# A change to a kernel

A Trainium2 kernel in Tile. Each change is traced through the code before it is run; then its result is given, and at the end why.

## The inputs

From the reference program:

~~~python
D_MODEL = 1024
BATCH = 1
SEQ = 2048
DEPTH = 1
DEC_BATCH = 8
DEC_SEQ = 4
PAST_LEN = 16384
PAGE_SIZE = 128
MIX_WIDTH = 2 * D_MODEL
SSD_WIDTH = MIX_WIDTH // 2
SSD_HEAD_DIM = 64
SSD_HEADS = SSD_WIDTH // SSD_HEAD_DIM
SSD_GROUPS = 2
SSD_STATE = 128
SSD_CONV_DIM = SSD_WIDTH + 2 * SSD_GROUPS * SSD_STATE
GDN_WIDTH = MIX_WIDTH - SSD_WIDTH
GDN_HEAD_DIM = 128
GDN_HEADS = GDN_WIDTH // GDN_HEAD_DIM
GDN_KEY_WIDTH = GDN_HEADS * GDN_HEAD_DIM
GDN_CONV_DIM = 2 * GDN_KEY_WIDTH + GDN_WIDTH
CONV_K = 4
CHUNK = 64
NORM_EPS = 1e-6
ADA_DIM = 3 * D_MODEL
IN_SIZES = (SSD_WIDTH, SSD_CONV_DIM, SSD_HEADS, GDN_WIDTH, GDN_CONV_DIM, GDN_HEADS, GDN_HEADS)
IN_DIM = sum(IN_SIZES)
kernel_name = "hymba_ssd_gdn_adaln_step"
_first_inputs = setup_inputs
_narrow_inputs = setup_inputs
~~~

The reference program's inputs, by name, type and shape:

~~~text
x_prompt: float32 [1, 2048, 1024]
x_sample: float32 [8, 4, 1024]
state_ssd_conv: float32 [1, 8, 3, 1536]
state_ssm: float32 [1, 8, 16, 64, 128]
state_gdn_conv: float32 [1, 8, 3, 3072]
state_gdn: float32 [1, 8, 8, 128, 128]
c_prompt: float32 [1, 1024]
c_sample: float32 [8, 1024]
norm_w: float32 [1, 1024]
w_ada: float32 [1, 1024, 3072]
b_ada: float32 [1, 3072]
w_in: float32 [1, 1024, 6688]
ssd_conv_w: float32 [1, 4, 1536]
ssd_conv_b: float32 [1, 1536]
ssd_dt_bias: float32 [1, 16]
ssd_a_log: float32 [1, 16]
ssd_d: float32 [1, 16]
ssd_norm_w: float32 [1, 1024]
gdn_conv_w: float32 [1, 4, 3072]
gdn_dt_bias: float32 [1, 8]
gdn_a_log: float32 [1, 8]
gdn_norm_w: float32 [1, 128]
w_out: float32 [1, 2048, 1024]
final_norm_w: float32 [1024]
~~~

## The kernel

This version passes the check below. Parts that the changes do not touch are left out, as marked.

~~~python
from contextlib import ExitStack, contextmanager
import concourse.bass as bass
import concourse.tile as tile
from concourse import mybir
from concourse._compat import with_exitstack
F32 = mybir.dt.float32
F32R = mybir.dt.float32r
AF = mybir.ActivationFunctionType
ALU = mybir.AluOpType
X = mybir.AxisListType.X
P = 128
DM = 1024
SEQ = 2048
KD = 8
T = 512
NPC = SEQ // T
NC = T // P
NS = 32
SP = 3
NB = 8
PK = 4
NH = 4
EPS = 1e-6
NT = 36
def _bc(ap, shape):
    while len(ap.shape) < len(shape):
        ap = ap.unsqueeze(len(ap.shape))
    return ap.to_broadcast(shape)
# ... lines 29 to 34 left out
):
# ... lines 36 to 38 left out
    def nm(t):
        cnt[0] += 1
        return f"{t}_{cnt[0]}"
    def mk(pool, shape, tag, dt=F32):
        return pool.tile(shape, dt, tag=tag, name=nm(tag))
    const = ctx.enter_context(tc.tile_pool(name="const", bufs=1))
    dram = ctx.enter_context(tc.tile_pool(name="dram", bufs=1, space=bass.MemoryType.DRAM))
    ph1 = ctx.enter_context(ExitStack())
    pools = {}
    def psum_pools(stack, sizes, **kw):
        for tag, n in sizes.items():
            pools[tag] = stack.enter_context(
                tc.tile_pool(name=nm("ps" + tag), bufs=n, space=bass.MemoryType.PSUM, **kw))
    psum_pools(ph1, dict(ip=3, bk=3, ch=1, o=1))
    def psum(tag):
        return pools[tag].tile([P, 512], F32, tag=tag, name=nm("p" + tag))
    mixd = dram.tile([SEQ + NS, 2 * DM], F32, name="mixd")
    gated = dram.tile([9, DM], F32, name="gated")
    zsd = dram.tile([NS, 2 * DM], F32, name="zsd")
    cs = const.tile([P, 360], F32, name="cs")
# ... lines 59 to 66 left out
    vec = const.tile([P, 220], F32, name="vec")
# ... lines 68 to 71 left out
    ct = const.tile([P, KD, 9], F32, name="ct")
    nc.sync.dma_start(ct[:], c_t)
    rw = const.tile([P, 64], F32, name="rw")
    nc.sync.dma_start(rw[:], rows.partition_broadcast(P))
    ones = const.tile([P, P], F32, name="ones")
    g.memset(ones[:], 1.0)
    mhalf = const.tile([P, 8], F32, name="mhalf")
    g.memset(mhalf[:], -0.5)
    def rsq(out, in_):
        n = in_.shape[0]
        g.tensor_tensor(out, in_, mhalf[0:n, 0:in_.shape[1]], ALU.pow)
    cw = const.tile([P, NT, 4], F32, name="cw")
    cb = const.tile([P, NT], F32, name="cb")
    v.tensor_scalar(cw[:], vec[:, 40:184].rearrange("p (t k) -> p t k", k=4), 0.5, None, ALU.mult)
    v.tensor_scalar(cb[:], vec[:, 184:220], 0.5, None, ALU.mult)
    gbias = rw[:, 0:24]
    dskip = rw[:, 48:64]
    nega = const.tile([P, 24], F32, name="nega")
    s.activation(nega[:], rw[:, 24:48], AF.Exp)
    v.tensor_scalar(nega[:], nega[:], -1.0, None, ALU.mult)
    mod = const.tile([P, KD, 9], F32, name="mod")
    s1 = const.tile([P, KD, 9], F32, name="s1")
    hw = ph1.enter_context(tc.tile_pool(name="hw", bufs=1))
    wp = ph1.enter_context(tc.tile_pool(name="wp", bufs=NH))
    xr = ph1.enter_context(tc.tile_pool(name="xr", bufs=3))
    keep = ph1.enter_context(tc.tile_pool(name="keep", bufs=1))
    b1 = ph1.enter_context(tc.tile_pool(name="b1", bufs=1))
    b2 = ph1.enter_context(tc.tile_pool(name="b2", bufs=2))
    pt2 = ph1.enter_context(tc.tile_pool(name="pt2", bufs=2))
    b4 = ph1.enter_context(tc.tile_pool(name="b4", bufs=5))
    trp = ph1.enter_context(tc.tile_pool(name="trp", bufs=4))
    cvp = ph1.enter_context(tc.tile_pool(name="cvp", bufs=6))
    events = []
    def at(tau, f):
        events.append((tau, len(events), f))
    marks = {}
    now = [0.0]
    def mark(e, ins):
        marks.setdefault(e, []).append((now[0], ins))
        return ins
    @contextmanager
    def hold(*engs, lag=0.0):
        with ExitStack() as st:
            for e in engs:
                old = [i for t, i in marks.get(e, ()) if t <= now[0] - lag]
                if old:
                    st.enter_context(tc.issue_after(old[-1].ins))
            yield
    th9 = keep.tile([P, KD, 9], F32, name="th9")
    sc = keep.tile([P, KD, 9], F32, name="sc")
# ... lines 122 to 124 left out
    ADA = ("kT", "vs", "qd", "kd", "A", "U")
# ... lines 126 to 141 left out
    def ada_shift(hb):
        ada_cols(hb, mod[:, hb * 4:hb * 4 + 4, :])
    def ada_scale(hb):
        ks = slice(hb * 4, hb * 4 + 4)
        ada_cols(2 + hb, s1[:, ks, :])
        v.scalar_tensor_tensor(s1[:, ks, :], s1[:, ks, :], 1.0, _bc(nw[:, ks], [P, 4, 9]), ALU.add, ALU.mult)
    def ada_gate(j):
        pa = []
        def part(k0):
# ... lines 151 to 156 left out
            if k0 == KD - 2:
                brow = mk(b2, [P, NC, P], "E")[:].rearrange("p c t -> p (c t)")[0:9]
                nc.sync.dma_start(brow, b_gate[j * 512:(j + 1) * 512].partition_broadcast(9))
                rowt = mk(trp, [P, T], "tr")[0:9]
                v.tensor_tensor(rowt, pa[0][0:9, :], brow, ALU.add)
                nc.sync.dma_start(gated[:, j * 512:(j + 1) * 512], rowt)
        return part
    hhi = hw.tile([P, KD, T + NS], F32R, name="hhi")
    hlo = hw.tile([P, KD, T + NS], F32R, name="hlo")
    wghi = keep.tile([P, KD, 32], F32R, name="wghi")
    wglo = keep.tile([P, KD, 32], F32R, name="wglo")
    halo = keep.tile([P, NT, 3], F32, name="halo")
    g.memset(halo[:], 0.0)
    sraw = dram.tile([P, NT, NS], F32, name="sraw")
    sg = keep.tile([P, 8, P], F32, name="sg")
    g.memset(sg[:], 0.0)
    hs = keep.tile([P, 2, 512], F32, name="hs")
    g.memset(hs[:], 0.0)
    dtx = keep.tile([P, 8, 64], F32, name="dtx")
    dt2 = keep.tile([P, 8, 64], F32, name="dt2")
    p1x = keep.tile([P, 8, 64], F32, name="p1x")
    p2x = keep.tile([P, 8, 64], F32, name="p2x")
    for t in (dtx, dt2, p1x, p2x):
        g.memset(t[:], 0.0)
    lid = keep.tile([P, 8, 32], F32, name="lid")
    lgt = mk(b1, [P, 8, 32], "tl")
    g.memset(lid[:], 1.0)
    g.memset(lgt[:], 1.0)
    for q in range(4):
        for t, base in ((lid, -q), (lgt, -q - 1)):
            tq = t[32 * q:32 * q + 32]
            g.affine_select(tq, tq, pattern=[[-4, 8], [1, 32]], compare_op=ALU.is_ge, fill=0.0, base=base,
                            channel_multiplier=0)
    g.tensor_tensor(lid[:], lid[:], lgt[:], ALU.subtract)
    def split(hi, lo, src):
        s.copy(hi, src)
        v.tensor_tensor(lo, src, hi, ALU.subtract)
    def rstd(ssq, n, scale):
        w = ssq.shape[1]
        m = mk(b2, [P, NC], "m1")[0:n, 0:w]
        v.tensor_scalar(m, ssq, scale, EPS, ALU.mult, ALU.add)
        r = mk(b2, [P, NC], "r1")[0:n, 0:w]
        rsq(r, m)
        return r
    def load_wg():
        wg = mk(xr, [P, T], "xin")[:, 0:KD * 32].rearrange("p (k c) -> p k c", k=KD)
        nc.sync.dma_start(wg, w_gate)
        split(wghi[:], wglo[:], wg)
    def row_stats(src, n, ss, pool, tag):
        sh = mk(b2, [P, 2], "ssq2")
        xs = []
        for i in range(2):
            xt = mk(pool, [P, T], tag)
            nc.sync.dma_start(xt[0:n], src[:, i * 512:(i + 1) * 512])
            jk = mk(b1, [P, 512], "xsq", mybir.dt.bfloat16)
            s.activation(jk[0:n], xt[0:n], AF.Square, accum_out=sh[0:n, i:i + 1])
            xs.append(xt)
        v.tensor_tensor(ss, sh[0:n, 0:1], sh[0:n, 1:2], ALU.add)
        return xs
    stats = {}
    def stat_tile(p, tt, pool, tag):
        if tt == 0:
            stats[p] = mk(b1, [P, NC], "xss")
        t0 = p * T + tt * P
        row_stats(x_p[t0:t0 + P], P, stats[p][:, tt:tt + 1], pool, tag)
    def stat_row(p):
        r = rstd(stats[p][:], P, 1.0 / DM)
        dg = mk(b2, [P, NC, P], "E")
        for c in range(NC):
            v.tensor_scalar(dg[:, c, :], ident, r[:, c:c + 1], None, ALU.mult)
        pr = psum("bk")
        pe.matmul(pr[:], ones[:], dg[:].rearrange("p c t -> p (c t)"), start=True, stop=True)
        rb = mk(b1, [P, T], "sq")
        s.copy(rb[:], pr[:])
        stats[p] = rb
    xks = {}
    def stat_first():
        pr = psum("bk")
        for k in range(KD):
            xks[k] = xk = (mk(cvp, [P, T], "cv") if k < 6 else mk(b1, [P, T], ("xD", "xdt")[k - 6]))[:]
            nc.sync.dma_start(xk, x_pT[:, k, 0:T])
            sq_ = mk(b2, [P, NC, P], "EL"[k % 2])[:].rearrange("p c t -> p (c t)")
            s.activation(sq_, xk, AF.Square)
            for c in range(NC):
                pe.matmul(pr[:, c:c + 1], sq_[:, c * P:(c + 1) * P], ones[:, 0:1], start=(k == 0 and c == 0),
                          stop=(k == KD - 1), skip_group_check=True)
        stats[0] = mk(b1, [P, NC], "xss")
        v.tensor_copy(stats[0][:], pr[:, 0:NC])
    def h_load(p, k):
        if p:
            xks[k] = mk(trp, [P, T], "tr")[:]
            nc.sync.dma_start(xks[k], x_pT[:, k, p * T:(p + 1) * T])
        (g if p and k < PK else v).tensor_tensor(xks[k], xks[k], stats[p][:], ALU.mult)
    def h_make(p, k):
        xk = xks.pop(k)
        s.activation(hhi[:, k, 0:T], xk, AF.Identity, bias=mod[:, k, 0:1], scale=s1[:, k, 0:1])
        v.tensor_scalar(xk, xk, s1[:, k, 0:1], mod[:, k, 0:1], ALU.mult, ALU.add)
        v.tensor_tensor(hlo[:, k, 0:T], xk, hhi[:, k, 0:T], ALU.subtract)
    def h_sample():
        ss = mk(b2, [P, 1], "ssq")[0:NS]
# ... lines 257 to 271 left out
    def gate_set(n, m, raw, tril, allones):
        def t(tag, w=24):
            return mk(b1, [P, w, m], f"g{m}_" + tag)[0:n]
# ... lines 275 to 292 left out
        v.tensor_tensor(e, e, ln, ALU.mult)
        sp = mk(b2 if m > 1 else const, [P, 24, m], f"g{m}_sp")[0:n]
        v.scalar_tensor_tensor(sp, u, 0.0, e, ALU.max, ALU.add)
        be = mk(b2 if m > 1 else const, [P, 8, m], f"g{m}_be")[0:n]
        s.activation(be, rt[:, 24:32, :], AF.Tanh, scale=0.5)
        v.tensor_scalar(be, be, 0.5, 0.5, ALU.mult, ALU.add)
# ... lines 299 to 305 left out
        pe.matmul(pc[0:n, 128:128 + w24], allones, agf, start=True, stop=True)
        gc = mk(b2 if m > 1 else const, [P, 24, m], f"g{m}_gc")[0:n]
        gcf = gc.rearrange("p h c -> p (h c)")
        v.tensor_copy(gcf, pc[0:n, 0:w24])
        ec = mk(b2 if m > 1 else const, [P, 24, m], f"g{m}_ec")[0:n]
        s.activation(ec, gc, AF.Exp)
        ed = mk(b2 if m > 1 else const, [P, 24, m], f"g{m}_ed")[0:n]
        edf = ed.rearrange("p h c -> p (h c)")
        v.tensor_tensor(edf, pc[0:n, 128:128 + w24], gcf, ALU.subtract)
        s.activation(ed, ed, AF.Exp)
        nec = mk(b2 if m > 1 else const, [P, 8, m], f"g{m}_nec")[0:n]
        v.tensor_scalar(nec, ec[:, 16:24, :], -1.0, None, ALU.mult)
        d = dict(n=n, m=m, sp=sp, be=be, gc=gc, ec=ec, ed=ed, nec=nec, ag=ag)
        if m > 1:
            et = mk(b2 if m > 1 else const, [P, 24, m], f"g{m}_et")[0:n]
            s.activation(et.rearrange("p h c -> p (h c)"), pc[0:n, 128:128 + w24], AF.Exp)
            d["et"] = et
# ... lines 323 to 327 left out
        rd = dram.tile([w24, n], F32, name=nm("rowsd"))
# ... lines 329 to 331 left out
    def gates(p):
        n = T + (NS if p == SP else 0)
        gr = mk(b1, [P, T], "sq")[0:32]
        grs = mk(b1, [P, NS], "grs")[0:32]
        nh = 2 if p == SP else 1
        w = n // nh
        for q in range(2):
            if q == 0 or p == SP:
                pg = psum("bk")
                i = 0
            c0 = q * w if p == SP else 0
            for k in (range(KD) if p == SP else range(q * 4, q * 4 + 4)):
                for a, b in ((wghi, hhi), (wghi, hlo), (wglo, hhi)):
                    pe.matmul(pg[0:32, 0:w], a[:, k, :], b[:, k, c0:c0 + w], start=(i == 0), stop=(i == 3 * KD - 1))
                    i += 1
            if i == 3 * KD:
                wq = min(w, T - c0)
                s.copy(gr[:, c0:c0 + wq], pg[0:32, 0:wq])
                if wq < w:
                    s.copy(grs, pg[0:32, wq:w])
            yield
        pt = psum("bk")
        for c in range(NC):
            pe.transpose(pt[:, c * 32:(c + 1) * 32], gr[:, c * P:(c + 1) * P], ident[0:32, 0:32])
        if p == SP:
            pe.transpose(pt[0:NS, 128:160], grs, ident[0:32, 0:32])
        raw = mk(b1, [P, NC + 1, 32], "g_raw")
        v.tensor_copy(raw[:, 0:NC], pt[:, 0:NC * 32].rearrange("p (c h) -> p c h", h=32))
        if p == SP:
            v.tensor_copy(raw[0:NS, NC, :], pt[0:NS, 128:160])
        state["raw"] = raw
        for d in gate_set(P, NC, raw[:, 0:NC, :], tri, ones[:]):
            if d:
                state[p] = d
            yield
    def gates_s():
        raw = state["raw"]
        for d in gate_set(NS, 1, raw[0:NS, NC:NC + 1, :], tri_s, blk_s):
            if d:
                state["s"] = d
            else:
                yield
        yield
        d = state["s"]
        agb = mk(b1, [P, 24, NB], "gs_agb")[0:NS]
        v.tensor_tensor(agb, _bc(d["ag"][:, :, 0], [NS, 24, NB]), bm_s.unsqueeze(1).to_broadcast([NS, 24, NB]),
                        ALU.mult)
        pc = psum("bk")
        pe.matmul(pc[:, 0:24 * NB], ones[0:NS, :], agb.rearrange("p h b -> p (h b)"), start=True, stop=True)
        et = const.tile([P, 24, NB], F32, name="gs_et")
        s.activation(et[:].rearrange("p h b -> p (h b)"), pc[:, 0:24 * NB], AF.Exp)
        d["et"] = et
        yield
    zw = {}
    n = 0
    for pr in range(4):
        zw["z", pr] = n
        n += 2
        for i in range(2):
            zw["g", pr * 2 + i] = n
            n += 3
        if pr % 2 == 1:
            zw["s", pr // 2] = n
            n += 10
    halves = []
    wt = {}
    def want(i0):
        for j in range(i0, min(i0 + NH, len(halves))):
# ... lines 400 to 404 left out
            if two:
                src = w_in[n:n + 2, :, hf * 2:hf * 2 + 2, :].rearrange("t p k c -> p t k c")
                mark("SP", nc.sync.dma_start(raw[:].rearrange("p (t k c) -> p t k c", t=2, k=2), src))
            else:
                mark("SP", nc.sync.dma_start(rv, w_in[n][:, hf * 4:hf * 4 + 4, :]))
            hi = mk(wp, [P, 4, P], "whi", F32R)
# ... lines 411 to 414 left out
    def halo_terms(t0, n):
        hc = mk(b2, [P, 6, 3], "hc")
        tm = mk(b2, [P, 6, 2], "hct")
        h, w = halo[:, t0:t0 + n, :], cw[:, t0:t0 + n, :]
        g.tensor_tensor(hc[:, 0:n, :], h, _bc(w[:, :, 0], [P, n, 3]), ALU.mult)
        g.tensor_tensor(tm[:, 0:n, :], h[:, :, 1:3], _bc(w[:, :, 1], [P, n, 2]), ALU.mult)
        g.tensor_tensor(hc[:, 0:n, 0:2], hc[:, 0:n, 0:2], tm[:, 0:n, :], ALU.add)
        g.tensor_tensor(tm[:, 0:n, 0:1], h[:, :, 2:3], _bc(w[:, :, 2], [P, n, 1]), ALU.mult)
        g.tensor_tensor(hc[:, 0:n, 0:1], hc[:, 0:n, 0:1], tm[:, 0:n, 0:1], ALU.add)
        return hc
    fills = []
    def fill(tau, parts):
        d = {}
        fills.append((tau, parts, d))
        return d
    def conv_tile(tau, n, p, ci, hc, dst):
        d = fill(tau, [(n, 0, False), (n, 1, False)])
        def mm(pp, hf, cols, i):
            hi, lo = wt[d["i0"] + hf]
            for k in range(4):
                kk = hf * 4 + k
                for a, b in ((hi, hhi), (hi, hlo), (lo, hhi)):
                    pe.matmul(pp, a[:, k, :], b[:, kk, cols], start=(i == 0), stop=(i == 23))
                    i += 1
        def conv(pp, c0, w, u, tail, hcv):
            s.activation(u[:, c0:c0 + w], pp[:, 0:w], AF.Identity, bias=cb[:, ci:ci + 1], scale=cw[:, ci, 3:4])
            for k in range(3):
                dd = 3 - k
                v.scalar_tensor_tensor(u[:, c0 + dd:c0 + w], pp[:, 0:w - dd], cw[:, ci, k:k + 1],
                                       u[:, c0 + dd:c0 + w], ALU.mult, ALU.add)
                if tail is not None:
                    v.scalar_tensor_tensor(u[:, c0:c0 + dd], tail[:, 3 - dd:3], cw[:, ci, k:k + 1],
                                           u[:, c0:c0 + dd], ALU.mult, ALU.add)
            if c0 == 0:
                v.tensor_tensor(u[:, 0:3], u[:, 0:3], hcv, ALU.add)
            if c0 + w == T:
                v.tensor_copy(halo[:, ci, :], pp[:, w - 3:w])
            s.activation(pp[:, 0:w], u[:, c0:c0 + w], AF.Tanh)
            mark("DVE", v.scalar_tensor_tensor(u[:, c0:c0 + w], pp[:, 0:w], 1.0, u[:, c0:c0 + w], ALU.add, ALU.mult))
        def q0():
            want(d["i0"])
            d["pp"] = pp = psum("ip")
            if p != SP:
                mm(pp[:], 0, slice(0, T), 0)
                return
            nb = (T + NS) // 2
            mm(pp[:, 0:nb], 0, slice(0, nb), 0)
            mm(pp[:, 0:nb], 1, slice(0, nb), 12)
            d["u"] = u = dst()
            d["tail"] = tail = mk(b2, [P, 3], "tail")
            s.copy(tail[:], pp[:, nb - 3:nb])
            conv(pp, 0, nb, u, None, hc())
        def q1():
            if p != SP:
                want(d["i0"] + 1)
                mm(d["pp"][:], 1, slice(0, T), 12)
                conv(d["pp"], 0, T, dst(), None, hc())
                return
            nb = (T + NS) // 2
            w = T - nb
            pp = psum("ip")
            mm(pp[:, 0:nb], 0, slice(nb, 2 * nb), 0)
            mm(pp[:, 0:nb], 1, slice(nb, 2 * nb), 12)
            sr = mk(b2, [P, NS], "sr")
            s.copy(sr[:], pp[:, w:nb])
            nc.sync.dma_start(sraw[:, ci, :], sr[:])
            conv(pp, nb, w, d["u"], d["tail"], None)
        at(tau, q0)
        at(tau + 1, q1)
    def z_pair(tau, n, p, mcol, done):
        d = fill(tau, [(n, j, True) for j in range(4)])
        def quantum(j):
            want(d["i0"] + j)
            ws = [w[:].rearrange("p (t k) c -> p t k c", t=2) for w in wt[d["i0"] + j]]
            for bk in range(2):
                if j == 0:
                    d[bk] = psum("ip")
                for k in range(2 * j, 2 * j + 2):
                    for i in range(2):
                        c = bk * 2 + i
                        cols = slice(c * P, (c + 1) * P)
                        zmm(d[bk][:, i * 256:(i + 1) * 256], k, cols, ws, i == 0)
            if p == SP:
                if j == 0:
                    d["s"] = psum("bk")
                for k in range(2 * j, 2 * j + 2):
                    zmm(d["s"][0:NS, 0:256], k, slice(T, T + NS), ws, True)
            if j == 3:
                zt = mk(b4, [P, NC, 256], "z")
                for bk in range(2):
                    zf = zt[:, bk * 2:bk * 2 + 2, :].rearrange("p a b -> p (a b)")
                    s.activation(zf, d[bk][:], AF.Tanh, scale=0.5)
                    v.scalar_tensor_tensor(zf, zf, 1.0, d[bk][:], ALU.add, ALU.mult)
                if p == SP:
                    zs_ = mk(trp, [P, T], "tr")[0:NS, 0:256]
                    s.activation(zs_, d["s"][0:NS, 0:256], AF.Tanh, scale=0.5)
                    v.scalar_tensor_tensor(zs_, zs_, 1.0, d["s"][0:NS, 0:256], ALU.add, ALU.mult)
                    nc.sync.dma_start(zsd[:, mcol:mcol + 256], zs_)
                done(zt)
        def zmm(out, k, cols, ws, first):
            for e, (a, b) in enumerate(((hhi, 0), (hhi, 1), (hlo, 0))):
                pe.matmul(out.rearrange("p (t c) -> p t c", t=2), a[:, k, cols], ws[b][:, :, k % 2, :],
                          start=(first and k == 0 and e == 0), stop=(k == KD - 1 and e == 2), skip_group_check=True)
        for j in range(4):
            at(tau + j, lambda j=j: quantum(j))
    def gdn_pair(p, pr, so, zq, e, dch):
        st = dict()
        h0 = 2 * pr
        G = lambda: state[p]
        def pair_tile(tag):
            st[tag] = mk(pt2, [P, 8, P], tag)
            return st[tag]
        def kdst(b):
            if b == 0:
                pair_tile("kT")
            return st["kT"][:, b * 4:b * 4 + 4, :].rearrange("p c t -> p (c t)")
        def tdst(name, b):
            st[name, b] = mk(trp, [P, T], "tr")
            return st[name, b][:]
        def kT(b, c):
            return st["kT"][:, b * 4 + c, :]
        tiles_ = []
        for b, j in ((0, 1), (0, 0), (1, 1), (1, 0), (0, 2), (1, 2)):
            dst = (lambda b=b: kdst(b)) if j == 1 else (lambda b=b, j=j: tdst("qkv"[j], b))
            tiles_.append((zw["g", h0 + b] + j, 3 * (h0 + b) + j, lambda b=b, j=j: st["hc"][:, 3 * b + j, :], dst))
        def get_hc():
            st["hc"] = halo_terms(6 * pr, 6)
        at(so - 1, get_hc)
        z_pair(zq, zw["z", pr], p, DM + pr * 256, lambda zt: st.update(z=zt))
        for i, (n, ci, hc, dst) in enumerate(tiles_):
            conv_tile(so + 2 * i, n, p, ci, hc, dst)
        def e_load(b):
            st["E", b] = eb = mk(b2, [P, NC, P], "E")
            hh = 16 + h0 + b
            with hold("SP"):
                nc.sync.dma_start(eb[:].rearrange("p c t -> p (c t)"),
                                  G()["rd"][hh * NC:(hh + 1) * NC, :].rearrange("c t -> (c t)").partition_broadcast(P))
        def e_make(b):
            eb = st["E", b]
            hh = 16 + h0 + b
            if b == 0:
                pair_tile("qd")
            with hold("ACT"):
                s.activation(st["qd"][:, b * 4:b * 4 + 4, :], eb[:], AF.Exp)
            g.tensor_tensor(eb[:], eb[:], _bc(G()["gc"][:, hh, :], [P, NC, P]), ALU.subtract)
            g.affine_select(eb[:], eb[:], pattern=[[0, NC], [1, P]], compare_op=ALU.is_ge, fill=-1e30, base=0,
                            channel_multiplier=-1)
            s.activation(eb[:], eb[:], AF.Exp)
        for b in range(2):
            at(so + (8.3 if pr == 0 else 4.2) + 0.8 * b, lambda b=b: e_load(b))
            at(so + (9.9 if pr == 0 else 6.2) + b * 1.1, lambda b=b: e_make(b))
        def turn(src):
            pt = psum("bk")
            for c in range(NC):
                pe.transpose(pt[:, c * P:(c + 1) * P], src[:, c * P:(c + 1) * P], ident)
            return pt
        def squares(pt, n2, b):
            for c in range(NC):
                jk = mk(b1, [P, P], "njk", mybir.dt.bfloat16)
                s.activation(jk[:], pt[:, c * P:(c + 1) * P], AF.Square, accum_out=n2[:, b * NC + c:b * NC + c + 1])
        def trk(b):
            if b == 0:
                pair_tile("kd")
                st["nk"] = mk(b2, [P, 8], "nk")
            pt = turn(st["kT"][:, b * 4:b * 4 + 4, :].rearrange("p c t -> p (c t)"))
            squares(pt, st["nk"], b)
            v.tensor_tensor(st["kd"][:, b * 4:b * 4 + 4, :], pt[:].rearrange("p (c t) -> p c t", c=NC),
                            _bc(G()["ed"][:, 16 + h0 + b, :], [P, NC, P]), ALU.mult)
            if b == 1:
                nk = st["nk"]
                v.tensor_scalar(nk[:], nk[:], EPS, None, ALU.add)
                ri = mk(b2, [P, 8], "ri")
                rsq(ri[:], nk[:])
                rk = mk(b2, [P, 8], "rk")
                g.tensor_tensor(rk[:], nk[:], ri[:], ALU.mult)
                cj = mk(b2, [P, 8], "cj")
                g.tensor_tensor(cj[:], ri[:], ri[:], ALU.mult)
                g.tensor_tensor(cj[:].rearrange("p (b c) -> p b c", b=2), cj[:].rearrange("p (b c) -> p b c", b=2),
                                G()["be"][:, h0:h0 + 2, :], ALU.mult)
                ncj = mk(b2, [P, 8], "ncj")
                g.tensor_scalar(ncj[:], cj[:], -1.0, None, ALU.mult)
                st.update(rk=rk, cj=cj, ncj=ncj)
        def trq(b):
            if b == 0:
                st["nq"] = mk(b2, [P, 8], "nq")
            pt = turn(st["q", b])
            squares(pt, st["nq"], b)
            if b == 1:
                nq = st["nq"]
                v.tensor_scalar(nq[:], nq[:], EPS, None, ALU.add)
                ri = mk(b2, [P, 8], "ri")
                rsq(ri[:], nq[:])
                sq_ = mk(b2, [P, 8], "sqs")
                g.tensor_scalar(sq_[:], ri[:], float(P) ** -0.5, None, ALU.mult)
                st["s"] = sq_
        def trv(b):
            if b == 0:
                pair_tile("vs")
            pt = turn(st["v", b])
            v.tensor_tensor(st["vs"][:, b * 4:b * 4 + 4, :], pt[:].rearrange("p (c t) -> p c t", c=NC),
                            _bc(st["rk"][:, b * 4:b * 4 + 4], [P, NC, P]), ALU.mult)
        def kk(b):
            if b == 0:
                pair_tile("U")
                pair_tile("A")
            U, A, eb, qT = st["U"], st["A"], st["E", b], st["q", b]
            for c2 in range(NC // 2):
                pk = psum("bk")
                for i in range(2):
                    c = c2 * 2 + i
                    pe.matmul(pk[:, i * 256:i * 256 + 128], kT(b, c), kT(b, c), start=True, stop=True)
                    pe.matmul(pk[:, i * 256 + 128:i * 256 + 256], kT(b, c), qT[:, c * P:(c + 1) * P], start=True,
                              stop=True)
                for i in range(2):
                    c = c2 * 2 + i
                    v.scalar_tensor_tensor(U[:, b * 4 + c, :], pk[:, i * 256:i * 256 + 128],
                                           st["ncj"][:, b * 4 + c:b * 4 + c + 1], eb[:, c, :], ALU.mult, ALU.mult)
                v.tensor_tensor(A[:, b * 4 + c2 * 2:b * 4 + c2 * 2 + 2, :],
                                pk[:].rearrange("p (c i t) -> p c i t", c=2, i=2)[:, :, 1, :],
                                eb[:, c2 * 2:c2 * 2 + 2, :], ALU.mult)
            qd = st["qd"][:, b * 4:b * 4 + 4, :].rearrange("p c t -> p (c t)")
            g.tensor_tensor(qd, qd, qT[:], ALU.mult)
        for b in range(2):
            at(so + (5.2, 9.2)[b], lambda b=b: trk(b))
            at(so + (7.2, 11.2)[b], lambda b=b: trq(b))
            at(so + (13.4, 15.4)[b], lambda b=b: trv(b))
            at(so + (12.2, 14.2)[b], lambda b=b: kk(b))
        def ud_store():
            st["ud"] = ud = dram.tile([4, 8, 32, 32], F32, name=nm("ud"))
            for b in range(4):
                nc.sync.dma_start(ud[b].rearrange("c j i -> j c i"), st["U"][32 * b:32 * b + 32, :, 32 * b:32 * b + 32])
        def ul_load():
            st["ul"] = ul = mk(b1, [P, 1024], "ul")
            with hold("SP"):
                nc.sync.dma_start(ul[:], st["ud"][:].rearrange("b c j i -> (b c) (j i)").partition_broadcast(4))
            st["dl"] = dl = mk(b2, [P, 8, 32], "dl")
            g.tensor_copy(dl[:], lid[:])
            st["tl"] = mk(b1, [P, 8, 32], "tl")
        def lane(m):
            dl, tmp = st["dl"], st["tl"]
            ul = st["ul"][:].rearrange("p (j i) -> p j i", j=32)
            r = m // 4 + 1
            w = 31 - m
            with ExitStack() as stk:
                if m == 0:
                    stk.enter_context(hold("DVE", lag=2))
                if r == 1:
                    v.scalar_tensor_tensor(dl[:, 0, m + 1:32], ul[:, m, m + 1:32], dl[:, 0, m:m + 1],
                                           dl[:, 0, m + 1:32], ALU.mult, ALU.add)
                else:
                    v.tensor_tensor(tmp[:, 0:r, 0:w], _bc(dl[:, 0:r, m], [P, r, w]),
                                    ul[:, m, m + 1:32].unsqueeze(1).to_broadcast([P, r, w]), ALU.mult)
                    v.tensor_tensor(dl[:, 0:r, m + 1:32], dl[:, 0:r, m + 1:32], tmp[:, 0:r, 0:w], ALU.add)
        def dd_store():
            st["dd"] = dd = dram.tile([4, 8, 32, 32], F32, name=nm("dd"))
            nc.sync.dma_start(dd[:].rearrange("b c (r g) i -> g (b c) r i", g=4), st["dl"][:])
        def dd_load():
            U = st["U"]
            with hold("SP"):
                for b in range(4):
                    nc.sync.dma_start(U[32 * b:32 * b + 32, :, 32 * b:32 * b + 32],
                                      st["dd"][b].rearrange("c j i -> j c i"))
        at(so + 14.3, ud_store)
        at(so + 15.8, ul_load)
        for m in range(31):
            at(so + 18 + m * 0.23, lambda m=m: lane(m))
        at(so + 24.9, dd_store)
        at(so + 26.6, dd_load)
        def b2_0():
            U = st["U"]
            with hold("DVE", lag=2.6):
                v.transpose(dtx[0:32, :, 0:32], U[0:32, :, 0:32])
                v.transpose(dtx[64:96, :, 32:64], U[64:96, :, 64:96])
                v.transpose(dt2[0:32, :, 0:32], U[0:32, :, 0:32])
                v.transpose(dt2[32:64, :, 32:64], U[32:64, :, 32:64])
        def b2_1():
            U = st["U"]
            pw = psum("bk")
            for c in range(8):
                pe.matmul(pw[:, c * 64:(c + 1) * 64], U[:, c, :], dtx[:, c, :], start=True, stop=True)
            pwv = pw[:].rearrange("p (c n) -> p c n", c=8)
            v.tensor_copy(p1x[32:64, :, 0:32], pwv[32:64, :, 0:32])
            s.copy(p1x[96:128, :, 32:64], pwv[96:128, :, 32:64])
        def b2_2():
            U = st["U"]
            pz = psum("bk")
# ... lines 701 to 711 left out
        def b2_3():
            U = st["U"]
            pw = psum("bk")
            for c in range(8):
                pe.matmul(pw[:, c * 64:(c + 1) * 64], U[:, c, :], dt2[:, c, :], start=True, stop=True)
            s.copy(p2x[64:128], pw[64:128, :].rearrange("p (c n) -> p c n", c=8))
        def b2_4():
            U = st["U"]
            pz = psum("bk")
            for c in range(8):
                pe.matmul(pz[0:64, c * 64:(c + 1) * 64], p2x[:, c, :], U[:, c, 64:128], start=True, stop=True)
            v.tensor_copy(U[0:64, :, 64:128], pz[0:64, :].rearrange("p (c n) -> p c n", c=8))
        at(so + 32.4 + e, b2_0)
        for i, f in enumerate((b2_1, b2_2, b2_3, b2_4)):
            at(so + 33 + e + 1.3 * i, f)
        def hop(c, i):
            sl = [slice(b * P, (b + 1) * P) for b in range(2)]
            S = [sg[:, h0 + b, :] for b in range(2)]
# ... lines 730 to 741 left out
            elif i == 1:
# ... lines 743 to 746 left out
                for b in range(2):
                    s.mul(vp[:, b], p2[:, sl[b]], st["cj"][:, b * 4 + c:b * 4 + c + 1])
            else:
                p3, po, vp = psum("ch"), st["po"], st["vp"]
                for b in range(2):
# ... lines 752 to 760 left out
        def fin():
# ... lines 762 to 767 left out
            for i in range(8):
                b, c = divmod(i, 4)
                zs_ = z[:, c, b * P:(b + 1) * P]
                v.scalar_tensor_tensor(zs_, qd[:, i, :], co[:, i:i + 1], zs_, ALU.mult, ALU.mult)
            nc.sync.dma_start(mixd[p * T:(p + 1) * T, DM + pr * 256:DM + (pr + 1) * 256].rearrange(
                "(c t) d -> t c d", t=P), z[:])
        for c in range(NC):
            for i in range(3):
                at(so + 38.2 + e + (3 * c + i) * dch, lambda c=c, i=i: hop(c, i))
        at(so + 37.9 + e + 12 * dch, fin)
    def out_coef(st_s, ss, n, m, pool):
        a = mk(pool, [P, m], "oa")[0:n]
        g.tensor_tensor(a, st_s, st_s, ALU.mult)
        g.tensor_tensor(a, a, ss, ALU.mult)
        g.tensor_scalar(a, a, 1.0 / P, EPS, ALU.mult, ALU.add)
        b = mk(pool, [P, m], "ob")[0:n]
        rsq(b, a)
        g.tensor_tensor(b, b, st_s, ALU.mult)
        g.tensor_scalar(b, b, 0.5, None, ALU.mult)
        return b
    def ssd_out(n, py, poff, xD, ec, z0, z1, rows_, gi, p1, p2):
        t = mk(p1, [P, 512], "st")[0:n]
        v.tensor_tensor(t.rearrange("p (h d) -> p h d", h=8), poff.rearrange("p (h d) -> p h d", h=8),
# ... lines 791 to 800 left out
        v.tensor_scalar(m, ss, 0.25 / 512, EPS, ALU.mult, ALU.add)
        r = mk(p2, [P, 1], "yr")[0:n]
        rsq(r, m)
        v.tensor_scalar(y, y, r, 0.5, ALU.mult, ALU.mult)
        nc.sync.dma_start(mixd[rows_, gi * 512:(gi + 1) * 512], y)
    def ssd_group(p, gi, tx, tf, tch, dch):
        st = {}
        G = lambda: state[p]
        wn = zw["s", gi]
        h8 = slice(gi * 8, gi * 8 + 8)
        H = hs[:, gi, :]
        def get_hc():
            st["hc"] = halo_terms(24 + 6 * gi, 6)
        at(tx - 1.5, get_hc)
        def dst(i):
            st["cv", i] = mk(cvp, [P, T], "cv")
            return st["cv", i][:]
        for i, n in enumerate((wn + 2, wn + 5, wn + 6, wn + 7, wn + 8, wn + 9)):
            conv_tile(tx + 2 * i if i < 4 else tf + 2 * (i - 4), n, p, 24 + 6 * gi + i,
                      lambda i=i: st["hc"][:, i, :], lambda i=i: dst(i))
        for i in range(2):
            z_pair(tf + 4 + 4 * i, wn + 3 * i, p, gi * 512 + i * 256, lambda zt, i=i: st.update({("z", i): zt}))
        def chunk(c):
            cs_ = slice(c * P, (c + 1) * P)
            d = {}
            def load():
                rv = G()["rd"][:].rearrange("(h c) t -> h c t", c=NC)
                d["gms"] = []
                for q in range(2):
                    L = mk(b2, [P, 4, P], "L")
                    with hold("SP"):
                        nc.sync.dma_start(L[:], rv[gi * 8 + q * 4:gi * 8 + q * 4 + 4, c, :].partition_broadcast(P))
                    d["gms"].append(L)
            def decay():
                for q, L in enumerate(d["gms"]):
                    with hold("POOL"):
                        g.tensor_tensor(L[:], L[:], _bc(G()["gc"][:, gi * 8 + q * 4:gi * 8 + q * 4 + 4, c], [P, 4, P]),
                                        ALU.subtract)
                    g.affine_select(L[:], L[:], pattern=[[0, 4], [1, P]], compare_op=ALU.is_ge, fill=-1e30, base=0,
                                    channel_multiplier=-1)
                    s.activation(L[:], L[:], AF.Exp)
            def first():
                psc = psum("bk")
                BT, CT = st["cv", 4], st["cv", 5]
                pe.matmul(psc[:, 0:P], BT[:, cs_], CT[:, cs_], start=True, stop=True)
                pe.transpose(psc[:, P:2 * P], BT[:, cs_], ident)
                sct = mk(b1, [P, 2, P], "sct")
                s.copy(sct[:].rearrange("p a b -> p (a b)"), psc[:, 0:2 * P])
# ... lines 849 to 858 left out
                for L in d["gms"]:
                    v.tensor_tensor(L[:], sct[:, 0:1, :].to_broadcast([P, 4, P]), L[:], ALU.mult)
                d.update(sct=sct, xdt=xdt, xD=xD)
            def second():
                poff = psum("bk")
                pe.matmul(poff[:], st["cv", 5][:, cs_], H, start=True, stop=True)
                py = psum("bk")
                for i in range(8):
                    pe.matmul(py[:, i * 64:(i + 1) * 64], d["gms"][i // 4][:, i % 4, :],
                              d["xdt"][:, i * 64:(i + 1) * 64], start=True, stop=True)
                xdv = d["xdt"][:].rearrange("p (h d) -> p h d", h=8)
                g.tensor_tensor(xdv, xdv, _bc(G()["ed"][:, h8, c], [P, 8, 64]), ALU.mult)
                r0 = p * T + c * P
                ssd_out(P, py[:], poff[:], d["xD"][:], G()["ec"][:, h8, c], st["z", 0][:, c, :], st["z", 1][:, c, :],
                        slice(r0, r0 + P), gi, b1, b2)
            def third():
                pst = psum("bk")
                pe.matmul(pst[:], d["sct"][:, 1, :], d["xdt"][:], start=True, stop=True)
                Hv = H.rearrange("p (h d) -> p h d", h=8)
                v.tensor_tensor(Hv, Hv, _bc(G()["et"][:, h8, c], [P, 8, 64]), ALU.mult)
                v.tensor_tensor(H, H, pst[:], ALU.add)
            t = tch + c * dch
            at(t - 4.5, load)
            at(t - 2.5, decay)
            at(t, first)
            at(t + 3.3, second)
            at(t + 4.7, third)
        for c in range(NC):
            chunk(c)
    QP = 106
    for p in range(NPC):
        base = QP * p
        if p:
            for k in range(KD):
                at(base - (4.6 if k < 4 else 2.4 - 0.5 * (k - 4)), lambda p=p, k=k: h_load(p, k))
                at(base - 3.1 + k // 2, lambda p=p, k=k: h_make(p, k))
        gg = gates(p)
        for i, t in enumerate((0, 1, 2.6, 5.2, 7.2) if p else (0, 2.5, 3.6, 5.7, 7.3)):
            at(base + t, lambda gg=gg: next(gg))
        if p == SP:
            gs = gates_s()
            for i in range(4):
                at(base + 20.3 + 3 * i, lambda: next(gs, None))
        lp = p == NPC - 1
        gdn_pair(p, 0, base + 2, base + 14, 2, 1.32)
        ssd_group(p, 0, base + 18, base + 42, base + 50.5, 4.9)
        gdn_pair(p, 1, base + 26, base + 38, 2, 1.4)
        gdn_pair(p, 2, base + 54, base + 66, 2, 1.4)
        ssd_group(p, 1, base + 70, base + 94, base + 102.5, 4.9)
        gdn_pair(p, 3, base + 78, base + 90, 0.3 if lp else 2, 1.3 if lp else 1.4)
        if p + 1 < NPC:
            for tt in range(NC):
                at(base + 60.4 + 4 * tt, lambda p=p, tt=tt: stat_tile(p + 1, tt, xr, "xin"))
            at(base + 90.4, lambda p=p: stat_row(p + 1))
            if p + 1 == SP:
                at(base + 94.4, h_sample)
    for _, parts, d in sorted(fills, key=lambda e: e[0]):
        d["i0"] = len(halves)
        halves.extend(parts)
    end = QP * NPC
    for j in range(2):
        part = ada_gate(j)
        for i in range(4):
            at(end + 1.5 + 8 * j + 2 * i, lambda part=part, i=i: part(2 * i))
    def second_half():
        ada_shift(1)
        ada_scale(1)
        for k in range(4, KD):
            h_load(0, k)
            h_make(0, k)
    at(2.3, second_half)
    with tc.manual_schedule(engines={mybir.EngineType.PE}):
# ... lines 931 to 935 left out
        for k in range(4):
            h_load(0, k)
            h_make(0, k)
        for now[0], _, f in sorted(events, key=lambda e: e[:2]):
            f()
    nc.sync.dma_start(conv_p, halo[:].rearrange("p t r -> p (t r)"))
    nc.sync.dma_start(ssm_p, hs[:].rearrange("p a b -> p (a b)"))
    nc.sync.dma_start(gdn_p, sg[:].rearrange("p a b -> p (a b)"))
    ph1.close()
    psum_pools(ctx, dict(ip=3, bk=2, ch=2, o=1), reuse_waits="tile")
    def pool2(name, bufs):
        return ctx.enter_context(tc.tile_pool(name=name, bufs=bufs, reuse_waits="tile"))
# ... lines 948 to 950 left out
    for k in range(16):
        wo = pool2(f"wo{k}", 1)
        wohi.append(wo.tile([P, DM], F32R, name=f"wohi{k}"))
        wolo.append(wo.tile([P, DM], F32R, name=f"wolo{k}"))
    w1 = pool2("w1", 1)
    gp = w1.tile([P, DM], F32, name="gp")
    nc.sync.dma_start(gp[:], gated[0, :].partition_broadcast(P))
    fw = w1.tile([P, DM], F32, name="fw")
    nc.sync.dma_start(fw[:], fnw.partition_broadcast(P))
    gsm = w1.tile([NS, DM], F32, name="gsm")
    for b in range(NB):
        nc.sync.dma_start(gsm[b * 4:(b + 1) * 4, :], gated[1 + b, :].partition_broadcast(4))
    def load_wo(k):
        raw = mk(c2, [P, DM], "x2")
        nc.sync.dma_start(raw[:], w_out[k * P:(k + 1) * P, :])
        v.tensor_scalar(raw[:], raw[:], mixw[:, k:k + 1], None, ALU.mult)
        split(wohi[k][:], wolo[k][:], raw[:])
    def out_quarter(n, pos, q, mx, k0, tag="ch"):
        pt = psum(tag)
        for k in range(4):
            kk = k0 + k
            pe.transpose(pt[:, k * P:k * P + n], mx[0:n, kk * P:(kk + 1) * P], ident[0:n, 0:n])
        mh = mk(c3, [P, 4, P], "mh", F32R)
        ml = mk(c3, [P, 4, P], "ml", F32R)
# ... lines 975 to 977 left out
        for k in range(4):
            for hb in range(2):
                ns_ = slice(hb * 512, (hb + 1) * 512)
                for j, (a, b) in enumerate(((mh, wohi), (mh, wolo), (ml, wohi))):
                    pe.matmul(pos[hb][0:n, :], a[:, k, 0:n], b[q * 4 + k][:, ns_],
                              start=(q == 0 and k == 0 and j == 0), stop=(q == 3 and k == 3 and j == 2))
    def load_mx(r0, n, q, w):
        mx = mk(c2, [P, DM], "mx2")
        nc.sync.dma_start(mx[0:n, 0:w], mixd[r0:r0 + n, q * 512:q * 512 + w])
        return mx
# ... lines 988 to 1012 left out
    def out_tile(r0, n, gate, xsrc, ydst):
        pos = [psum("ip"), psum("ip")]
        for q in range(4):
            if q % 2 == 0:
                mx = load_mx(r0, n, q, 1024)
            out_quarter(n, pos, q, mx, q % 2 * 4)
        out_end(n, pos, gate, xsrc, ydst)
# ... lines 1020 to 1044 left out
    def decay_s(h0, n, G):
        es = mk(s1p, [P, n, NS], "ses%d" % n)[0:NS]
        nc.sync.dma_start(es, G["rd"][h0:h0 + n, :].partition_broadcast(NS))
        v.tensor_tensor(es, es, _bc(G["gc"][:, h0:h0 + n, 0], [NS, n, NS]), ALU.subtract)
        v.tensor_tensor(es, es, neg_s.unsqueeze(1).to_broadcast([NS, n, NS]), ALU.min)
        s.activation(es, es, AF.Exp)
        return es
    def gdn_sample(h, G):
# ... lines 1053 to 1083 left out
        A = mk(s2p, [P, NS], "sA")[0:NS]
        v.tensor_tensor(A, pt[0:NS, 2 * P:2 * P + NS], es, ALU.mult)
        U = mk(s2p, [P, NS], "sU")[0:NS]
# ... lines 1087 to 1095 left out
        kqv = kq[:, 0:476].rearrange("p (b s) -> p b s", s=68)
        for j, t in enumerate((kT, qT)):
            g.tensor_copy(kqv[:, :, 32 * j:32 * j + 4], t[:, 0:28].rearrange("p (b t) -> p b t", b=7))
            g.tensor_copy(kq[:, 476 + 32 * j:480 + 32 * j], t[:, 28:32])
# ... lines 1100 to 1122 left out
        co = out_coef(sc_, ss, NS, 1, s2p)
        zt = wk2[:, 2, :]
        nc.sync.dma_start(zt, zsd[:, DM + h * P:DM + (h + 1) * P])
        mx = wk2[:, 3, :]
        v.scalar_tensor_tensor(mx, ot, co, zt, ALU.mult, ALU.mult)
        nc.sync.dma_start(mixd[SEQ:SEQ + NS, DM + h * P:DM + (h + 1) * P], mx)
        for i in range(2):
            vm = mk(s1p, [P, 4, P], "xD" if i == 0 else "st")[0:NS]
            v.tensor_tensor(vm, vp.unsqueeze(1).to_broadcast([NS, 4, P]), _bc(bm_s[:, i * 4:i * 4 + 4], [NS, 4, P]),
                            ALU.mult)
# ... lines 1133 to 1138 left out
    def ssd_sample(gi, G):
        h8 = slice(gi * 8, gi * 8 + 8)
        es = decay_s(gi * 8, 8, G)
        cv = conv_s_tiles(24 + 6 * gi, 6)
        BT, CT = cv[:, 4, :], cv[:, 5, :]
        pt = psum("bk")
# ... lines 1145 to 1161 left out
        py = psum("o")
# ... lines 1163 to 1170 left out
        for i in range(2):
            t = mk(s1p, [P, 4, P], "st" if i == 0 else "sth")[0:NS]
            v.tensor_tensor(t, btm.unsqueeze(1).to_broadcast([NS, 4, P]), _bc(bm_s[:, i * 4:i * 4 + 4], [NS, 4, P]),
                            ALU.mult)
            bms.append(t)
        poff = psum("bk")
        for b in range(NB):
            hb = mk(s3p, [P, 512], "L")
            nc.sync.dma_start(hb[:], h0_ssm[gi, b])
            pe.matmul(poff[0:NS, :], cm[:, b * NS:(b + 1) * NS], hb[:], start=(b == 0), stop=(b == NB - 1))
            pu = psum("bk")
# ... lines 1182 to 1184 left out
            v.tensor_tensor(hb[:], hb[:], pu[:], ALU.add)
            nc.sync.dma_start(ssm_s[gi, b], hb[:])
        zt = mk(s1p, [P, 512], "sth")[0:NS]
        nc.sync.dma_start(zt, zsd[:, gi * 512:(gi + 1) * 512])
        ssd_out(NS, py[0:NS, :], poff[0:NS, :], xD, G["ec"][:, h8, 0], zt[:, 0:256], zt[:, 256:512],
                slice(SEQ, SEQ + NS), gi, s1p, s2p)
    extra = [lambda h=h: gdn_sample(h, state["s"]) for h in range(8)]
    extra += [lambda gi=gi: ssd_sample(gi, state["s"]) for gi in range(2)]
    for t in range(G0, SEQ // P):
        if extra:
# ... lines 1195 to 1197 left out
_OUTS = [
# ... lines 1199 to 1201 left out
def _layout(inp):
# ... lines 1203 to 1207 left out
    offs = []
    for pr in range(4):
        offs += [zg + pr * 256, zg + pr * 256 + 128]
        for h in (2 * pr, 2 * pr + 1):
# ... lines 1212 to 1225 left out
    for gi in range(2):
# ... lines 1227 to 1268 left out
    def conv(t, nb):
        og = np.zeros((1, nb, 3, 3072), np.float32)
        os_ = np.zeros((1, nb, 3, 1536), np.float32)
        for n, (k, o) in enumerate(tiles):
            (og if k == "g" else os_)[0, :, :, o:o + P] = t[:, n].transpose(1, 2, 0)
        return os_, og
# ... lines 1275 to 1281 left out
def kernel(**inputs):
# ... lines 1283 to 1290 left out
    for name, a in arr.items():
        arrays[f"in_{name}"] = a
        args.append(nc.dram_tensor(f"in_{name}", a.shape, _mybir.dt.from_np(a.dtype), kind="ExternalInput").ap())
    for name, shape in _OUTS:
        args.append(nc.dram_tensor(f"out_{name}", shape, _mybir.dt.from_np(_np.dtype("float32")),
# ... lines 1296 to 1301 left out
~~~

## The check

Each version is built for the chip and then run in the instruction-level simulator with its race detector on. The run must end, and the outputs must be finite and agree with the reference within bounds. A version can fail by a data race, a semaphore race, a deadlock, NaN or inf, wrong values, a read of memory that it has not written, or a refusal by the build. The simulator fills memory that was never written with NaN and refuses most reads of bytes that still belong to an earlier tile. Tile gives a tile its slot at its first write; tiles of one tag take their slots in the order in which the code first writes them, while other ready work may be reordered; a deadlock over slots is found when the kernel is built.

## Change 1, to the kernel above

~~~diff
--- before.py
+++ after.py
@@ -98,7 +98,7 @@
     b1 = ph1.enter_context(tc.tile_pool(name="b1", bufs=1))
     b2 = ph1.enter_context(tc.tile_pool(name="b2", bufs=2))
     pt2 = ph1.enter_context(tc.tile_pool(name="pt2", bufs=2))
-    b4 = ph1.enter_context(tc.tile_pool(name="b4", bufs=5))
+    b4 = ph1.enter_context(tc.tile_pool(name="b4", bufs=4))
     trp = ph1.enter_context(tc.tile_pool(name="trp", bufs=4))
     cvp = ph1.enter_context(tc.tile_pool(name="cvp", bufs=6))
     events = []
@@ -235,7 +235,7 @@
         for k in range(KD):
             xks[k] = xk = (mk(cvp, [P, T], "cv") if k < 6 else mk(b1, [P, T], ("xD", "xdt")[k - 6]))[:]
             nc.sync.dma_start(xk, x_pT[:, k, 0:T])
-            sq_ = mk(b2, [P, NC, P], "EL"[k % 2])[:].rearrange("p c t -> p (c t)")
+            sq_ = mk(b2 if k % 2 else b4, [P, NC, P], "LE"[k % 2])[:].rearrange("p c t -> p (c t)")
             s.activation(sq_, xk, AF.Square)
             for c in range(NC):
                 pe.matmul(pr[:, c:c + 1], sq_[:, c * P:(c + 1) * P], ones[:, 0:1], start=(k == 0 and c == 0),
@@ -561,8 +561,8 @@
                             channel_multiplier=-1)
             s.activation(eb[:], eb[:], AF.Exp)
         for b in range(2):
-            at(so + (8.3 if pr == 0 else 4.2) + 0.8 * b, lambda b=b: e_load(b))
-            at(so + (9.9 if pr == 0 else 6.2) + b * 1.1, lambda b=b: e_make(b))
+            at(so + (9.4 if pr == 0 else 4.2) + 0.8 * b, lambda b=b: e_load(b))
+            at(so + (11.2 if pr == 0 else 6.8) + b * 1.1, lambda b=b: e_make(b))
         def turn(src):
             pt = psum("bk")
             for c in range(NC):
@@ -635,10 +635,10 @@
             qd = st["qd"][:, b * 4:b * 4 + 4, :].rearrange("p c t -> p (c t)")
             g.tensor_tensor(qd, qd, qT[:], ALU.mult)
         for b in range(2):
-            at(so + (5.2, 9.2)[b], lambda b=b: trk(b))
-            at(so + (7.2, 11.2)[b], lambda b=b: trq(b))
+            at(so + ((8.4, 9.9) if pr == 0 else (5.2, 9.2))[b], lambda b=b: trk(b))
+            at(so + ((7.4, 11.2) if pr == 0 else (7.2, 11.2))[b], lambda b=b: trq(b))
             at(so + (13.4, 15.4)[b], lambda b=b: trv(b))
-            at(so + (12.2, 14.2)[b], lambda b=b: kk(b))
+            at(so + ((13.6, 14.9) if pr == 0 else (12.2, 14.2))[b], lambda b=b: kk(b))
         def ud_store():
             st["ud"] = ud = dram.tile([4, 8, 32, 32], F32, name=nm("ud"))
             for b in range(4):
@@ -646,9 +646,9 @@
         def ul_load():
             st["ul"] = ul = mk(b1, [P, 1024], "ul")
             with hold("SP"):
-                nc.sync.dma_start(ul[:], st["ud"][:].rearrange("b c j i -> (b c) (j i)").partition_broadcast(4))
+                for q in range(4):
+                    nc.sync.dma_start(ul[32 * q:32 * q + 32], st["ud"][:].rearrange("b c j i -> (b c) (j i)"))
             st["dl"] = dl = mk(b2, [P, 8, 32], "dl")
-            g.tensor_copy(dl[:], lid[:])
             st["tl"] = mk(b1, [P, 8, 32], "tl")
         def lane(m):
             dl, tmp = st["dl"], st["tl"]
@@ -658,6 +658,8 @@
             with ExitStack() as stk:
                 if m == 0:
                     stk.enter_context(hold("DVE", lag=2))
+                if m == 0:
+                    v.tensor_copy(dl[:], lid[:])
                 if r == 1:
                     v.scalar_tensor_tensor(dl[:, 0, m + 1:32], ul[:, m, m + 1:32], dl[:, 0, m:m + 1],
                                            dl[:, 0, m + 1:32], ALU.mult, ALU.add)
@@ -667,19 +669,20 @@
                     v.tensor_tensor(dl[:, 0:r, m + 1:32], dl[:, 0:r, m + 1:32], tmp[:, 0:r, 0:w], ALU.add)
         def dd_store():
             st["dd"] = dd = dram.tile([4, 8, 32, 32], F32, name=nm("dd"))
-            nc.sync.dma_start(dd[:].rearrange("b c (r g) i -> g (b c) r i", g=4), st["dl"][:])
+            for q in range(4):
+                nc.sync.dma_start(dd[:].rearrange("b c (r g) i -> g (b c) r i", g=4)[q], st["dl"][32 * q:32 * q + 32])
         def dd_load():
             U = st["U"]
             with hold("SP"):
                 for b in range(4):
                     nc.sync.dma_start(U[32 * b:32 * b + 32, :, 32 * b:32 * b + 32],
                                       st["dd"][b].rearrange("c j i -> j c i"))
-        at(so + 14.3, ud_store)
-        at(so + 15.8, ul_load)
+        at(so + (15.1 if pr == 0 else 14.4), ud_store)
+        at(so + 16.3, ul_load)
         for m in range(31):
-            at(so + 18 + m * 0.23, lambda m=m: lane(m))
-        at(so + 24.9, dd_store)
-        at(so + 26.6, dd_load)
+            at(so + 20.5 + m * 0.23, lambda m=m: lane(m))
+        at(so + 27.7, dd_store)
+        at(so + 29.4, dd_load)
         def b2_0():
             U = st["U"]
             with hold("DVE", lag=2.6):
@@ -816,10 +819,10 @@
             st["cv", i] = mk(cvp, [P, T], "cv")
             return st["cv", i][:]
         for i, n in enumerate((wn + 2, wn + 5, wn + 6, wn + 7, wn + 8, wn + 9)):
-            conv_tile(tx + 2 * i if i < 4 else tf + 2 * (i - 4), n, p, 24 + 6 * gi + i,
+            conv_tile(tx + 2 * i if i < 4 else tf + 6 * (i - 4), n, p, 24 + 6 * gi + i,
                       lambda i=i: st["hc"][:, i, :], lambda i=i: dst(i))
         for i in range(2):
-            z_pair(tf + 4 + 4 * i, wn + 3 * i, p, gi * 512 + i * 256, lambda zt, i=i: st.update({("z", i): zt}))
+            z_pair(tf + 2 + 6 * i, wn + 3 * i, p, gi * 512 + i * 256, lambda zt, i=i: st.update({("z", i): zt}))
         def chunk(c):
             cs_ = slice(c * P, (c + 1) * P)
             d = {}
@@ -827,7 +830,7 @@
                 rv = G()["rd"][:].rearrange("(h c) t -> h c t", c=NC)
                 d["gms"] = []
                 for q in range(2):
-                    L = mk(b2, [P, 4, P], "L")
+                    L = mk(b4, [P, 4, P], "L")
                     with hold("SP"):
                         nc.sync.dma_start(L[:], rv[gi * 8 + q * 4:gi * 8 + q * 4 + 4, c, :].partition_broadcast(P))
                     d["gms"].append(L)
@@ -878,8 +881,8 @@
                 v.tensor_tensor(Hv, Hv, _bc(G()["et"][:, h8, c], [P, 8, 64]), ALU.mult)
                 v.tensor_tensor(H, H, pst[:], ALU.add)
             t = tch + c * dch
-            at(t - 4.5, load)
-            at(t - 2.5, decay)
+            at(t - 6, load)
+            at(t - 2.8, decay)
             at(t, first)
             at(t + 3.3, second)
             at(t + 4.7, third)
@@ -893,7 +896,7 @@
                 at(base - (4.6 if k < 4 else 2.4 - 0.5 * (k - 4)), lambda p=p, k=k: h_load(p, k))
                 at(base - 3.1 + k // 2, lambda p=p, k=k: h_make(p, k))
         gg = gates(p)
-        for i, t in enumerate((0, 1, 2.6, 5.2, 7.2) if p else (0, 2.5, 3.6, 5.7, 7.3)):
+        for i, t in enumerate((0, 1, 2.9, 7.3, 9.3) if p else (0, 2.5, 4.1, 8.3, 10.3)):
             at(base + t, lambda gg=gg: next(gg))
         if p == SP:
             gs = gates_s()
@@ -901,10 +904,10 @@
                 at(base + 20.3 + 3 * i, lambda: next(gs, None))
         lp = p == NPC - 1
         gdn_pair(p, 0, base + 2, base + 14, 2, 1.32)
-        ssd_group(p, 0, base + 18, base + 42, base + 50.5, 4.9)
+        ssd_group(p, 0, base + 18, base + 42, base + 53, 4.6)
         gdn_pair(p, 1, base + 26, base + 38, 2, 1.4)
         gdn_pair(p, 2, base + 54, base + 66, 2, 1.4)
-        ssd_group(p, 1, base + 70, base + 94, base + 102.5, 4.9)
+        ssd_group(p, 1, base + 70, base + 94, base + 105, 4.6)
         gdn_pair(p, 3, base + 78, base + 90, 0.3 if lp else 2, 1.3 if lp else 1.4)
         if p + 1 < NPC:
             for tt in range(NC):
~~~

### Trace

1. The hunks, in order.
 - `b4` goes from 5 to 4 bufs. Tag "z" has 4 KiB tiles.
 - `stat_first`: even k takes "L" from `b4`, odd k takes "E" from `b2`.
 - `e_load`, `e_make`, `trk`, `trq` and `kk` get new times, mainly for pr == 0.
 - `ul_load` becomes four DMAs into `ul`. The `dl` copy moves from GpSimd to VectorE in `lane(0)`.
 - `dd_store` becomes four DMAs.
 - Store, load and lane events move later.
 - In `ssd_group` the last conv tile and the first z pair move. "L" moves to `b4` (4 slots), and load and decay come earlier.
 - Gate times spread out. `tch` becomes 53 and 105, and `dch` falls from 4.9 to 4.6.

2. Space. "z" loses 4096 bytes, "L" in `b2` loses 2 × 2048, and "L" in `b4` gains 4 × 2048. The net is 0 bytes. `"LE"[k % 2]` with `b2 if k % 2 else b4` gives L/`b4` for k = 0 and E/`b2` for k = 1 and 7, so the names agree with their pools.

3. Do four "z" slots suffice? Writes relative to base come at 17, 41, 47, 53, 69, 93, 99, 105, then 123. Releases: pair 0 `fin` at 2+37.9+2+15.84 = 57.74, pair 1 at 82.7, SSD 0 at 53+13.8+3.3 = 70.1, pair 2 at 110.7. The fifth write (69) follows 57.74, the sixth (93) follows 82.7, the seventh and eighth follow 70.1, and 123 follows 110.7. Every release is emitted before the write that needs it.

4. "ip" has 3 slots. A z pair holds two and a conv tile one. The new order is conv 42–43, z 44–47, conv 48–49, z 50–53, then pair 2 from 54. Nothing overlaps. `fills` is sorted by the same tau, so the weight order follows.

5. "hc" and "cv". SSD 0's `hc` is last read at 49 (48 when p is SP). The next writes of tag "hc" come at 25, where pair 0's tile is free since 13, and at 53. "cv" tiles 4 and 5 are written by 49, before `first` at 53. They are read until 70.1, and their next writes come at 95 and 101. No conflict.

6. Gates against readers. For p = 0 the fifth `next` is at 10.3. `trk(0)` of pair 0 is at 2+8.4 = 10.4 and reads `G()["ed"]`. `e_load` is at 11.4 and reads `rd`. For p > 0 the fifth is at 9.3. The readers follow. `trq(0)` at 9.4 needs no gate data, and `st["q", 0]` was made at 5. `rk` comes from `trk(1)` at 11.9, before `trv` at 15.4.

7. The four-way DMAs. `ul[32 * q:32 * q + 32]` is [32, 1024] and its source is (4·8) × (32·32), so partition 32q + (b c) matches the former broadcast. In `dd_store`, `[q]` of the "g (b c) r i" view is [32, 8, 32], the shape of `st["dl"][32 * q:32 * q + 32]`. Row 4r + q agrees with the `base=-q` masks of `lid`. The layout is unchanged.

8. `v.tensor_copy(dl[:], lid[:])` is an SBUF fp32 copy on VectorE and is the first write of `dl`, ahead of the m = 0 update. Lane 30 is at so+27.4 and `dd_store` at so+27.7, then `dd_load` at 29.4 and `b2_0` at 32.4+e. The chain is in order.

9. "L" has 4 slots. Loads are at 47, 51.6, 56.2 and 60.8, and chunk 0 releases in `second` at 56.3. The third load is emitted 0.1 before the release. Does that lock? `second(0)` needs none of chunk 2's tiles and its weights were requested earlier. The DMA can wait while TensorE goes on, so this closes.

10. The `b1` tiles of a chunk. `sct = mk(b1, [P, 2, P], "sct")` and `xdt` have one slot each, and `third` reads both: `pe.matmul(pst[:], d["sct"][:, 1, :], d["xdt"][:], ...)`. With `dch` 4.9, `first(c+1)` at t+4.9 came after `third(c)` at t+4.7. With 4.6 it comes at t+4.6, before `third(c)`. The pairs are 57.6/57.7, 62.2/62.3 and 66.8/66.9, and in group 1 109.6/109.7, 114.2/114.3 and 118.8/118.9.

11. Consequence on TensorE, whose order is the code's under `manual_schedule`. `first(c+1)` fills `psc`, a "bk" bank. Its evacuation `s.copy(sct[:]..., psc[:, 0:2 * P])` needs the sole `sct` slot, which is freed only by `third(c)`'s matmul, later in TensorE's order. That matmul needs its own "bk" bank for `pst`. So `psc` stays held while `pst` is requested. One held bank of three does not yet close a cycle.

12. What else holds "bk" there? With p == SP, `z_pair` takes `d["s"] = psum("bk")` at j = 0 and evacuates it at j = 3. Pair 2 has zq = base+66, so `s` is held from 66 to 69. That covers 66.8/66.9, chunk 2 to chunk 3 of SSD 0. `s` and `psc` then hold two banks, and one remains.

13. The lines of `first` between the `sct` copy and the "L" multiply are left out. They make `xdt` and `xD`, which are 512 columns each. Time-major x needs 512 fp32 columns, and the Trainium skill gives a bank 512 fp32 per partition. `psc` already uses 256 of its columns, so another PSUM tile is implied, though its tag is not printed. If it is "bk" and `xdt` is written straight from it, it too waits for `third(2)` to free `xdt`. The banks are then `s`, `psc` and that tile, with none for `pst`. `s` cannot be freed before quanta 67 to 69, which follow `pst` on TensorE. That is a cycle.

14. A second exposure. At 109.6/109.7 the next p's gates lie between their third call (108.9) and fourth (113.3). A bank kept across that yield would do the same. Those lines are left out, so this is only possible.

15. Remaining slots. "E": the `kk` calls release before the next `e_load`, and `stat_row` at 90.4 follows `kk(0)` at 90.2. "tr" in SP: `zs_` at 17 follows `trv(0)` at 15.4 and `kk(0)` at 15.6. "cj" and "sqs" outlive no second successor. These close.

16. Weighing. Layouts, data order and the other slots hold, and Tile makes the semaphores. The inverted dependency not closed above is `first(c+1)` ahead of `third(c)` over single-slot `sct` and `xdt`, with "bk" at its limit in the SP pass. If the hidden transpose of x sits in "bk" until `xdt` is written, the build should find a slot deadlock. If it is evacuated elsewhere first, `pst` gets the last bank and the version runs. The forecast is a deadlock, with that reservation.

Verdict before the run: it deadlocks (chance of passing: 36 in 100).

### Result

The version passed the check. It also gave the right result on a Trainium2 chip.

## Why change 1 passed

A near version read memory that it had not written, or went out of bounds:

~~~text
RuntimeError: Attempt to read data for sbuf tensor U_179_915 (id: 177) accessed memory that's potentially conflicting with
  - U_38_276 (line 43, id: 59)
~~~

From that version to this one (the hunks that bear on the fault; 4 others are left out):

~~~diff
--- before.py
+++ after.py
@@ -636,8 +636,8 @@
             g.tensor_tensor(qd, qd, qT[:], ALU.mult)
         for b in range(2):
-            at(so + ((7.4, 9.6) if pr == 0 else (5.2, 9.2))[b], lambda b=b: trk(b))
-            at(so + ((8.4, 11.2) if pr == 0 else (7.2, 11.2))[b], lambda b=b: trq(b))
+            at(so + ((8.4, 9.9) if pr == 0 else (5.2, 9.2))[b], lambda b=b: trk(b))
+            at(so + ((7.4, 11.2) if pr == 0 else (7.2, 11.2))[b], lambda b=b: trq(b))
             at(so + (13.4, 15.4)[b], lambda b=b: trv(b))
-            at(so + ((13.2, 14.5) if pr == 0 else (12.2, 14.2))[b], lambda b=b: kk(b))
+            at(so + ((13.6, 14.9) if pr == 0 else (12.2, 14.2))[b], lambda b=b: kk(b))
         def ud_store():
             st["ud"] = ud = dram.tile([4, 8, 32, 32], F32, name=nm("ud"))
@@ -676,6 +678,6 @@
                     nc.sync.dma_start(U[32 * b:32 * b + 32, :, 32 * b:32 * b + 32],
                                       st["dd"][b].rearrange("c j i -> j c i"))
-        at(so + 14.3, ud_store)
-        at(so + 15.8, ul_load)
+        at(so + (15.1 if pr == 0 else 14.4), ud_store)
+        at(so + 16.3, ul_load)
         for m in range(31):
             at(so + 20.5 + m * 0.23, lambda m=m: lane(m))
~~~

The order most easily broken is `kk(1)` before `ud_store`. `kk(1)` writes blocks 4 to 7 of `U`, and `ud_store` reads all eight in `st["U"][32 * b:32 * b + 32, :, 32 * b:32 * b + 32]`. Events are emitted in sorted time, and an emitted read waits only for writes already emitted. In this version pr == 0 has `kk` at so+13.6 and 14.9, with `ud_store` at so+15.1. Other pairs have 14.2 before 14.4. In the starting kernel 14.2 before 14.3 protected every pair.

The near version moved `kk` for pr == 0 to `(13.2, 14.5)` but kept `at(so + 14.3, ud_store)`. With so = 2 the store is emitted at 16.3 and `kk(1)` at 16.5, so half of `U` is read before the new tile writes it. The message says just that: a read of `U_179_915` touched bytes still belonging to `U_38_276`. It names no instruction. The `ud_store` DMA is the likely reader, and the older `U` is likely one of the tiles staged under `ADA`, which lists "U".

The rule comes from the code's event order. The refusal comes from the message and the stated check.

The trace in hindsight. No step compared `kk(1)` with `ud_store`. Step 7 checked the layout of `ul` and `dd`, and step 8 began its chain at `dl`, assuming `U` was complete. The printed times settle it: 14.9 < 15.1 for pr == 0, and 14.2 < 14.4 otherwise.

Steps 13 and 16 were the wrong turn. Steps 10 to 12 count rightly: `first(c+1)` comes 0.1 before `third(c)`, and `s` plus `psc` leave one "bk" bank, which is enough for `pst`. Step 13 then supplied a third holder by assuming an x tile tagged "bk" that is kept until `xdt` is written. No printed line states this, and the version built and ran, so no such cycle exists. Step 14's exposure did not stop the passing version either. Step 9's "its weights were requested earlier" is misplaced, since `second` uses no streamed weights. Its conclusion on the "L" slots stands.

To carry over. When event times of a kernel emitted in sorted order are shifted, list for each tile every partial writer and the first whole-tile reader, and compare their times for each branch such as pr == 0. Here that pair is `kk(1)` and `ud_store`.
